# A change to a kernel

A Trainium2 kernel in raw Bass. Each change is traced through the code before it is run; then its result is given, and at the end why.

## The inputs

From the reference program:

~~~python
D_MODEL = 1024
BATCH = 1
SEQ = 256
DEPTH = 2
CHUNK = 64
N_BRANCH = 4
W_BRANCH = 512
LRU_HEADS = 8
LRU_BLOCK = W_BRANCH // LRU_HEADS
LRU_CONV = 4
LRU_C = 8.0
SWA_HEADS = 8
SWA_KV_HEADS = 2
SWA_HEAD_DIM = W_BRANCH // SWA_HEADS
SWA_WINDOW = 128
SWA_PREV_CHUNKS = SWA_WINDOW // CHUNK - 1
ROPE_THETA = 10000.0
MLSTM_HEADS = 4
MLSTM_HEAD_DIM = W_BRANCH // MLSTM_HEADS
CONV_WIDTH = 31
D_FF = 2816
FFN_RESIDUAL = 0.5
PLE_DIM = 256
N_NORMS = 4
LN_EPS = 1e-5
DEEPNORM_ALPHA = (2 * DEPTH) ** 0.25
DEEPNORM_BETA = (8 * DEPTH) ** -0.25
MASK_VALUE = -1e30
_COLS = (W_BRANCH, W_BRANCH,
         SWA_HEADS * SWA_HEAD_DIM, SWA_KV_HEADS * SWA_HEAD_DIM, SWA_KV_HEADS * SWA_HEAD_DIM,
         W_BRANCH, W_BRANCH, W_BRANCH, W_BRANCH, MLSTM_HEADS, MLSTM_HEADS,
         W_BRANCH, W_BRANCH,
         N_BRANCH * D_MODEL)
SPLIT_POINTS = tuple(int(c) for c in np.cumsum(_COLS)[:-1])
N_IN = int(sum(_COLS))
MLSTM_F_COL = SPLIT_POINTS[9]
~~~

The reference program's inputs, by name, type and shape:

~~~text
x: float32 [1, 256, 1024]
p: float32 [2, 1, 256, 256]
ln_g: float32 [2, 4, 1024]
ln_b: float32 [2, 4, 1024]
ffn_w_in: float32 [2, 2, 1024, 5632]
ffn_w_out: float32 [2, 2, 2816, 1024]
w_in: float32 [2, 1024, 8968]
b_in: float32 [2, 8968]
conv_w: float32 [2, 4, 512]
conv_b: float32 [2, 512]
w_rg: float32 [2, 2, 8, 64, 64]
b_rg: float32 [2, 2, 512]
lru_lambda: float32 [2, 512]
sinks: float32 [2, 8]
dw_w: float32 [2, 31, 512]
dw_b: float32 [2, 512]
cln_g: float32 [2, 512]
cln_b: float32 [2, 512]
w_br: float32 [2, 4, 512, 1024]
w_out: float32 [2, 1024, 1024]
ple_w: float32 [2, 256, 1024]
ple_gate_w: float32 [2, 1024, 1024]
ple_gate_b: float32 [2, 1024]
~~~

## The kernel

This version passes the check below. Parts that the changes do not touch are left out, as marked.

~~~python
from contextlib import ExitStack
import numpy as np
import concourse.bass as bass
from concourse import mybir
F32 = mybir.dt.float32
F32R = mybir.dt.float32r
ALU = mybir.AluOpType
ACT = mybir.ActivationFunctionType
AX_X = mybir.AxisListType.X
P = 128
DEPTH = 2
T = 256
TT = T // P
D = 1024
KD = D // P
DFF = 2816
NFF = DFF // 256
W = 512
KW = W // P
NB = 4
L = 64
NCH = T // L
PAD = L
TAPS = 31
LTAPS = 4
HEADS_C = 4
ALPHA = float((2 * DEPTH) ** 0.25)
# ... lines 28 to 51 left out
PC_DB, PC_CG, PC_CLB = 104, 108, 112
ROWS0 = 116
PC_DW = 116
PC_G = PC_DW + TAPS * KW
PC_B = PC_G + 32
PCN = PC_B + 32
# ... lines 58 to 79 left out
def build(nc, x, p, ln_g, ln_b, ffn_w_in, ffn_w_out, w_in, b_in, conv_w, conv_b, w_rg, b_rg,
# ... lines 81 to 83 left out
    with ctx:
        def sb(name, shape, dt=F32):
            return ctx.enter_context(nc.sbuf_tensor(name, shape, dt))
        def sem(name):
            return ctx.enter_context(nc.semaphore(name))
# ... lines 89 to 91 left out
        xtok = sb("xtok", [P, TT, D])
        big = sb("big", [P, 2176])
        r = big[:, 0:TT * D].rearrange("p (t d) -> p t d", t=TT)
        g_bc = sb("g_bc", [P, D])
        b_bc = sb("b_bc", [P, D])
        wide = sb("wide", [P, 2080])
        xT = wide[:, 0:KD * T].rearrange("p (k t) -> p k t", k=KD)
        xhi = sb("xhi", [P, KD, PAD + T], F32R)
        xlo = sb("xlo", [P, KD, PAD + T], F32R)
# ... lines 101 to 104 left out
        S = sb("S", [P, 8, 1024])
        kc = sb("kc", [P, K_N])
        pc = sb("pc", [P, DEPTH, PCN])
# ... lines 108 to 110 left out
        cvb = sb("cvb", [P, W])
# ... lines 112 to 116 left out
        rstd = sb("rstd", [P, TT])
        stats = sb("stats", [P, TT, 2, 6])
        mv = sb("mv", [P, TT, 2])
        lam4 = sb("lam4", [P, DEPTH, KW])
# ... lines 121 to 129 left out
        axp = wide[:, 0:KW * (T + LTAPS - 1)].rearrange("p (m t) -> p m t", m=KW)
        vext = wide[:, 1040:1040 + 1032].rearrange("p (s h e) -> p s h e", s=2, h=4)
        merged = xT
# ... lines 133 to 135 left out
        E1 = b_bc[:, 0:512].rearrange("p (h t) -> p h t", h=4)
# ... lines 137 to 140 left out
        kr = S[:, 3, 0:2 * (PAD + T)].rearrange("p (m t) -> p m t", m=2)
# ... lines 142 to 147 left out
        ps = ctx.enter_context(nc.psum_tensor("ps", [P, 8, 512], F32))
# ... lines 149 to 187 left out
        gb_in = sem("gb_in")
        gelu_made = sem("gelu_made")
        glu_made = sem("glu_made")
        h_made = sem("h_made")
        hc_T = sem("hc_T")
        hc_made = sem("hc_made")
        hhi_made = sem("hhi_made")
# ... lines 195 to 201 stand in the diff
        lay_in = sem("lay_in")
        mean_done = sem("mean_done")
        mhi_made = sem("mhi_made")
        mlo_made = sem("mlo_made")
        num_done = sem("num_done")
        om_made = sem("om_made")
        om_sqrt = sem("om_sqrt")
# ... lines 209 to 231 left out
        rows_in = [sem(f"rows_in{l}") for l in range(DEPTH)]
# ... lines 233 to 240 left out
        u_made = sem("u_made")
        var_made = sem("var_made")
        vec_step = sem("vec_step")
        vw_made = sem("vw_made")
        whi_made = sem("whi_made")
        wlo_made = sem("wlo_made")
# ... lines 247 to 253 stand in the diff
        z_made = sem("z_made")
        zs_made = sem("zs_made")
        phi = bhi[:, 0, 0:2, :]
        plo = blo[:, 0, 0:2, :]
        block = ctx.enter_context(nc.Block())
        @block.sync
        def _(sp):
            def chunk(c, src, shape, j=0):
                slot = c % RING
                if not (isinstance(j, int) and c < RING):
                    sp.wait_ge(wlo_made, RING * j + (c - RING + 1))
# ... lines 265 to 270 left out
                for u in range(2):
                    a = (slice(None), slice(None), u) if len(shape) == 3 else \
                        (slice(None), slice(u * shape[0] // 2, (u + 1) * shape[0] // 2))
                    sp.dma_start(dst[a], src[a]).then_inc(raw_full[slot], 16)
            def tiles(w, k0, kn, c0, cn):
                return w.rearrange("(k p) n -> p k n", p=P)[:, k0:k0 + kn, c0:c0 + cn]
            def ffn(c0, l, f):
# ... lines 278 to 286 left out
                with sp.Fori(1, NFF - 1) as j:
# ... lines 288 to 291 left out
            for t in range(TT):
                sp.dma_start(xtok[:, t, :], x[0, P * t:P * t + P, :]).then_inc(x_in, 16)
            sp.dma_start(kc[:, K_ID:K_ID + P], consts[:, K_ID:K_ID + P]).then_inc(ident_in, 16)
            for l in range(DEPTH):
                base = l * CHUNKS
                ffn(base + AT_FFN1, l, 0)
                for g, off in enumerate(GROUPS):
                    for kk in range(2):
# ... lines 300 to 302 left out
                        else:
                            chunk(c, tiles(w_in[l], 4 * kk, 4, off, W), (4, W))
                c = base + AT_STEP
                for n in ORDER:
                    for hf_ in range(2):
                        for kk in range(2):
                            chunk(c, tiles(w_in[l], 4 * kk, 4, GATES + n * D + hf_ * W, W), (4, W))
                            c += 1
                        chunk(c, tiles(w_br[l, n], 0, 4, hf_ * W, W), (4, W))
                        c += 1
                for kk in range(2):
                    for cg in range(2):
                        chunk(c, tiles(w_out[l], 4 * kk, 4, cg * W, W), (4, W))
                        c += 1
                ffn(base + AT_FFN2, l, 1)
                chunk(base + AT_PW, tiles(ple_w[l], 0, 2, 0, D), (2, D))
                c = base + AT_PG
                for kk in range(2):
# ... lines 321 to 330 stand in the diff
        def _(pool):
            step = [0]
            def link(ins):
                step[0] += 1
                ins.then_inc(pool_step, 1)
                pool.wait_ge(pool_step, step[0])
            def load_gb(l, i):
                for dst, src in ((g_bc, ln_g), (b_bc, ln_b)):
                    pool.dma_start(dst[:, :], src[l, i:i + 1, :].to_broadcast([P, D])).then_inc(gb_in, 16)
            def load_layer(l):
# ... lines 341 to 348 left out
                pool.dma_start(cvb[:, :], b_in[l:l + 1, C_V:C_V + W].to_broadcast([P, W])).then_inc(lay_in, 16)
                pool.dma_start(bvb[:, :], b_in[l:l + 1, B_V:B_V + P].to_broadcast([P, P])).then_inc(lay_in, 16)
                pool.dma_start(snk[:, :], sinks[l:l + 1, :].to_broadcast([P, 8])).then_inc(lay_in, 16)
            def convolution(l):
# ... lines 353 to 355 left out
                for k in range(TAPS):
                    if k == 0:
                        for m in range(n):
                            ins = nc.gpsimd.tensor_scalar(yc[:, m, :], gl[:, m, 0:T], pc[:, l, PC_DW + m:PC_DW + m + 1],
                                                          pc[:, l, PC_DB + m:PC_DB + m + 1], ALU.mult, ALU.add)
                    else:
                        prod = g_bc[:, 0:n * T].rearrange("p (m t) -> p m t", m=n)
                        for m in range(n):
                            w = PC_DW + KW * k + m
                            ins = nc.gpsimd.tensor_scalar(prod[:, m, :], gl[:, m, k:k + T], pc[:, l, w:w + 1], 0.0,
                                                          ALU.mult, ALU.add)
                        link(ins)
                        ins = nc.gpsimd.tensor_tensor(yc[:, 0:n, :], yc[:, 0:n, :], prod, ALU.add)
# ... lines 369 to 371 left out
            nc.gpsimd.memset(xhi[:, :, 0:PAD].bitcast(F32), 0.0)
            nc.gpsimd.memset(xlo[:, :, 0:PAD].bitcast(F32), 0.0)
            nc.gpsimd.memset(half[:, :], -0.5)
            nc.gpsimd.memset(ones_d[:, :], 1.0 / W)
            link(nc.gpsimd.memset(wbd[:, :, :], 0.0))
            for l in range(DEPTH):
# ... lines 378 to 399 left out
            for l in range(DEPTH):
                for i in range(4):
                    nn = 4 * l + i
                    for t in range(TT):
                        pool.wait_ge(var_made, 2 * nn + t + 1)
                        link(nc.gpsimd.tensor_scalar(rstd[:, t:t + 1], mv[:, t, 1:2], EPS, None, ALU.add))
                        nc.gpsimd.tensor_tensor(rstd[:, t:t + 1], rstd[:, t:t + 1], half[:, 0:1],
                                                ALU.pow).then_inc(rstd_made, 1)
                    if i == 1:
# ... lines 409 to 424 stand in the diff
                        load_gb((nn + 1) // 4, (nn + 1) % 4)
                    if i == 1:
                        if l + 1 < DEPTH:
                            load_layer(l + 1)
        @block.scalar
        def _(act):
            made = [0]
            step = [0]
            def link(ins):
                step[0] += 1
                ins.then_inc(act_step, 1)
                act.wait_ge(act_step, step[0])
            def hi(c, j=0, kv=False):
# ... lines 438 to 441 left out
                if kv:
                    src = raw[:, slot, 0:1024].rearrange("p (k n) -> p k n", k=4)
                    dst = whi[:, slot, 0:1536].rearrange("p (k n) -> p k n", k=4)
                    for h in range(2):
                        for u in range(2):
                            nc.scalar.copy(dst[:, :, 128 * h + 64 * u:128 * h + 64 * u + 64],
                                           src[:, :, 64 * h:64 * h + 64])
                    nc.scalar.copy(dst[:, :, 256:384], src[:, :, 128:256]).then_inc(whi_made, 1)
                else:
                    nc.scalar.copy(whi[:, slot, :], raw[:, slot, :]).then_inc(whi_made, 1)
            def his(upto, kv=()):
                while made[0] < min(upto, DEPTH * CHUNKS):
                    hi(made[0], kv=made[0] in kv)
                    made[0] += 1
            def ffn(c0, n0, middle=None):
                def group(n, c, par, j=0):
# ... lines 458 to 462 left out
                    nc.scalar.copy(hhi[:, par, :, :], hf[:, :, :]).then_inc(hhi_made, 1)
# ... lines 464 to 466 left out
                if middle is not None:
                    middle()
                with act.Fori(0, (NFF - 1) // 2) as j:
                    for u in range(2):
                        hi(c + 3 * u, 2 * j)
                        hi(c + 3 * u + 1, 2 * j)
# ... lines 473 to 491 stand in the diff
                                               func, bias=pc[:, l, col + m:col + m + 1])
                ins.then_inc(signal, 1)
            def flat(bank, n):
                return ps[:, bank:bank + n, :].rearrange("p a b -> p (a b)")
            his(1)
            split_x(0)
            for l in range(DEPTH):
                base = l * CHUNKS
                kv = (base + AT_STEP - 2, base + AT_STEP - 1)
                ffn(base + AT_FFN1, 2 * l * NFF)
# ... lines 502 to 508 stand in the diff
                def group(g):
                    his(base + AT_IN + 2 * g + 4, kv)
                    act.wait_ge(chunk_used, base + AT_IN + 2 * g + 2)
                    his(base + AT_IN + 2 * g + 5, kv)
                group(0)
                evac(l, sg, ACT.Sigmoid, bias_col(D_G), 0, sgd_made)
# ... lines 515 to 517 left out
                evac(l, axp[:, :, LTAPS - 1:], ACT.Identity, bias_col(A_X), 0, ax_made)
                act.wait_ge(f_abs, l + 1)
                nc.scalar.activation(S[0:4, 7, 768:1024], S[0:4, 7, 512:768], ACT.Exp, scale=-1.0).then_inc(f_exp, 1)
# ... lines 521 to 524 left out
                evac(l, s4(6), ACT.Identity, bias_col(C_Q), 0, cq_made)
# ... lines 526 to 530 left out
                for m in range(KW):
                    nc.scalar.activation(s4(5)[:, m, :], s4(3)[:, m, :], ACT.Exp, scale=lam4[:, l, m:m + 1])
                for m in range(KW):
                    ins = nc.scalar.activation(s4(0)[:, m, :], s4(3)[:, m, :], ACT.Tanh, scale=lam4[:, l, m:m + 1])
                ins.then_inc(a_made, 1)
                group(5)
                evac(l, s4(7), ACT.Identity, bias_col(C_K), 2, ck_made)
                act.wait_ge(om_made, l + 1)
                nc.scalar.activation(S[:, 0, :], S[:, 3, :], ACT.Sqrt, scale=-1.0).then_inc(om_sqrt, 1)
                act.wait_ge(e_arg, l + 1)
                nc.scalar.activation(S[:, 1, :], S[:, 1, :], ACT.Exp, scale=-1.0)
                nc.scalar.activation(b_bc[:, 0:512], b_bc[:, 0:512], ACT.Exp, scale=-1.0).then_inc(e_made, 1)
                nc.scalar.activation(emm[:, :, :], acol[:, 2:4, :], ACT.Exp, scale=-1.0).then_inc(emm_made, 1)
                group(6)
                act.wait_ge(bA_made, l + 1)
                nc.scalar.copy(bhi[:, 0, :, :], s4(5)).then_inc(bhi_made, 1)
# ... lines 547 to 550 left out
                evac(l, qraw, ACT.Identity, bias_col(B_Q), 0, bq_made)
                group(9)
                evac(l, qraw[:, 4:6, :], ACT.Identity, PC_K2, 2, bk_made, tiles=2)
                for s in range(8):
                    n = ORDER[s // 2]
                    if s == 4:
                        act.wait_ge(chunk_used, base + AT_STEP + 3 * s)
                        act.wait_ge(bD_made, l + 1)
                        nc.scalar.copy(bhi[:, 1, :, :], s4(1)).then_inc(bhi_made, 1)
                    his(base + AT_STEP + 3 * s + 4)
                    if s == 0:
                        act.wait_ge(bC_made, l + 1)
                        nc.scalar.copy(bhi[:, 1, :, :], s4(3)).then_inc(bhi_made, 1)
# ... lines 564 to 567 left out
                    evac(l, sg, ACT.Sigmoid, bias_col(GATES + n * D + (s % 2) * W), 0, sig_made)
                    if s == 1:
                        act.wait_ge(s_done, l + 1)
                        for pr in range(2):
                            ins = nc.scalar.activation(S[:, 6 + pr, :], flat(4 + 2 * pr, 2), ACT.Identity, scale=0.125)
# ... lines 573 to 579 left out
                    if s == 3:
# ... lines 581 to 583 left out
                        for m in range(KW):
                            ins = nc.scalar.activation(s4(1)[:, m, :], yc[:, m, :], ACT.Silu,
                                                       scale=pc[:, l, PC_CG + m:PC_CG + m + 1],
                                                       bias=pc[:, l, PC_CLB + m:PC_CLB + m + 1])
                        ins.then_inc(bD_made, 1)
                    if s == 4:
                        act.wait_ge(p_T, l + 1)
                        for pr in range(2):
                            ins = nc.scalar.copy(S[:, 4 + pr, :], flat(4 + 2 * pr, 2))
                        ins.then_inc(pt_made, 1)
                    if s == 5:
                        act.wait_ge(bB_made, l + 1)
                        nc.scalar.copy(bhi[:, 0, :, :], s4(2)).then_inc(bhi_made, 1)
                for h in range(2):
                    act.wait_ge(prod_made, 8 * l + 7 + h)
# ... lines 599 to 611 stand in the diff
                    z = S[:, 5 + t, W * c:W * c + W]
                    nc.scalar.activation(z, z, ACT.Sigmoid).then_inc(zs_made, 1)
                    if a == 0:
                        his(base + CHUNKS + 1)
                    if a == 2:
# ... lines 617 to 623 stand in the diff
            step = [0]
            def link(ins):
                step[0] += 1
                ins.then_inc(vec_step, 1)
                dve.wait_ge(vec_step, step[0])
            def lo(c, j=0, kv=False):
                slot = c % RING
                dve.wait_ge(whi_made, c + 1 + RING * j)
                if kv:
# ... lines 633 to 635 left out
                    for a, b, w in [(0, 0, 64), (64, 0, 64), (128, 64, 64), (192, 64, 64), (256, 128, 128)]:
                        ins = nc.vector.tensor_tensor(dst[:, :, a:a + w], src[:, :, b:b + w],
                                                      high[:, :, a:a + w].bitcast(F32), ALU.subtract)
                    ins.then_inc(wlo_made, 1)
                else:
                    nc.vector.tensor_tensor(wlo[:, slot, :], raw[:, slot, :], whi[:, slot, :].bitcast(F32),
                                            ALU.subtract).then_inc(wlo_made, 1)
            def los(upto, kv=()):
                while made[0] < min(upto, DEPTH * CHUNKS):
                    lo(made[0], kv=made[0] in kv)
                    made[0] += 1
            def ffn(c0, n0, middle=None):
                def group(n, par):
# ... lines 649 to 655 left out
                    nc.vector.tensor_tensor(hlo[:, par, :, :], hf[:, :, :], hhi[:, par, :, :].bitcast(F32),
                                            ALU.subtract).then_inc(hlo_made, 1)
                los(c0 + 4)
                c = made[0]
                group(n0, 0)
                if middle is not None:
                    middle()
                with dve.Fori(0, (NFF - 1) // 2) as j:
                    for u in range(2):
                        lo(c + 3 * u, 2 * j)
                        lo(c + 3 * u + 1, 2 * j)
# ... lines 667 to 689 stand in the diff
                nn = 4 * l + i
# ... lines 691 to 703 stand in the diff
                    if c == 1:
                        link(ins)
                        nc.vector.bn_aggr(mv[:, t, :], stats[:, t, :, :].rearrange("p a b -> p (a b)")).then_inc(var_made, 1)
                    if a == 2:
                        normalise(0)
# ... lines 709 to 715 stand in the diff
            def ffn_quarters(n, last_chunk):
                def make(a, t, c):
                    if a < 3:
                        dve.wait_ge(down_done, 3 * n + a + 1)
                    else:
                        dve.wait_ge(chunk_used, last_chunk + 1)
                    residual(t, c, ps[:, 4 + 2 * t + c, :])
                return [(t, c, lambda a=a, t=t, c=c: make(a, t, c)) for a, (t, c) in enumerate(BY_TOKENS)]
            def log1p(t, s, e, q, pl, between=None):
                link(nc.vector.tensor_scalar(s, e, 2.0, None, ALU.add))
# ... lines 726 to 729 left out
                if between is not None:
                    between()
                for k in (13, 11, 9, 7, 5, 3):
                    link(nc.vector.scalar_tensor_tensor(pl, pl, 1.0 / k, q, ALU.add, ALU.mult))
                link(nc.vector.scalar_tensor_tensor(t, pl, 1.0, s, ALU.add, ALU.mult))
            def conv_taps(l, k0, k1):
                m = KW - 1
                for k in range(k0, k1):
                    w = pc[:, l, PC_DW + KW * k + m:PC_DW + KW * k + m + 1]
                    src = gl[:, m, k:k + T]
                    if k == 0:
                        ins = nc.vector.tensor_scalar(yc[:, m, :], src, w, pc[:, l, PC_DB + m:PC_DB + m + 1],
                                                      ALU.mult, ALU.add)
                    else:
                        ins = nc.vector.scalar_tensor_tensor(yc[:, m, :], src, w, yc[:, m, :], ALU.mult, ALU.add)
# ... lines 745 to 748 left out
            def branch_low(slot, src, count):
                dve.wait_ge(bhi_made, count)
                nc.vector.tensor_tensor(blo[:, slot, :, :], src, bhi[:, slot, :, :].bitcast(F32),
                                        ALU.subtract).then_inc(blo_made, 1)
            def merged_low(l, h):
                dve.wait_ge(mhi_made, 2 * l + h + 1)
                nc.vector.tensor_tensor(xlo[:, 4 * h:4 * h + 4, PAD:PAD + T], merged[:, 4 * h:4 * h + 4, :],
                                        xhi[:, 4 * h:4 * h + 4, PAD:PAD + T].bitcast(F32),
                                        ALU.subtract).then_inc(mlo_made, 1)
                los(l * CHUNKS + AT_OUT + 2 + h)
            def parameters():
                for l in range(DEPTH):
                    dve.wait_ge(prow_T, l + 1)
                    nc.vector.tensor_copy(pc[:, l, 0:ROWS0], ps[:, 2 + l, 0:ROWS0])
                    nc.vector.tensor_copy(pc[:, l, ROWS0:PC_G], ps[:, 2 + l, P:P + TAPS * KW])
                    nc.vector.tensor_copy(pc[:, l, PC_G:PCN], ps[:, 2 + l, 2 * P:2 * P + 64]).then_inc(pc_made, 1)
            def decay_arguments():
                dve.wait_ge(pc_made, DEPTH)
                for l in range(DEPTH):
                    lam = pc[:, l, PC_LAM:PC_LAM + 4]
# ... lines 769 to 771 left out
                    if l + 1 < DEPTH:
                        link(ins)
                    else:
                        ins.then_inc(lam_abs, 1)
            def recurrence_rates():
                dve.wait_ge(lam_exp, 1)
                log1p(spt[:, 4, :], spt[:, 2, :], spt[:, 1, :], spt[:, 3, :], spt[:, 4, :])
                link(nc.vector.tensor_scalar(spt[:, 4, :], spt[:, 4, :], 2.0, None, ALU.mult))
                link(nc.vector.tensor_tensor(spt[:, 4, :], spt[:, 4, :], spt[:, 5, :], ALU.add))
# ... lines 781 to 787 stand in the diff
                ffn(base + AT_FFN1, 2 * l * NFF)
                los(base + AT_IN + 1)
                if l == 0:
                    parameters()
                norm(l, 0, ffn_quarters(2 * l, base + AT_IN - 1), base + AT_IN + 2)
                if l == 0:
                    decay_arguments()
                def group(g):
                    los(base + AT_IN + 2 * g + 4, kv)
                    dve.wait_ge(chunk_used, base + AT_IN + 2 * g + 2)
# ... lines 798 to 804 stand in the diff
                if l == 0:
                    recurrence_rates()
                los(base + AT_IN + 4, kv)
                rw = [S[0:4, 7, 256 * k:256 * k + 256] for k in range(4)]
                rt = [S[0:4, 6, 256 * k:256 * k + 256] for k in range(4)]
                group(1)
                dve.wait_ge(sgd_made, l + 1)
                for m in range(KW):
                    ins = nc.vector.scalar_tensor_tensor(
                        gl[:, m, TAPS - 1:], ps[:, 2 + m // 2, 256 * (m % 2):256 * (m % 2) + 256],
                        pc[:, l, bias_col(D_A) + m:bias_col(D_A) + m + 1], sg[:, m, :], ALU.add, ALU.mult)
# ... lines 816 to 820 left out
                nc.vector.tensor_scalar(rw[0], ps[0:4, 7, 0:256], bif[:, 0:1], None, ALU.add)
                link(nc.vector.tensor_scalar(rw[1], ps[0:4, 7, 256:512], bif[:, 1:2], None, ALU.add))
# ... lines 823 to 828 left out
                link(nc.vector.scalar_tensor_tensor(rw[1], rt[3], -2.0, rw[1], ALU.mult, ALU.add))
                link(nc.vector.tensor_tensor_scan(rt[0], kc[0:4, K_ONE:K_ONE + T], rw[1], 0.0, ALU.mult, ALU.add))
                link(nc.vector.tensor_tensor(rows[:, 0, :], rw[0], rt[0], ALU.subtract))
                link(nc.vector.tensor_tensor_scan(rows[:, 1, :], rows[:, 0, :], rows[:, 0, :], 0.0, ALU.max, ALU.max))
                nc.vector.tensor_tensor(rows[:, 2, :], rows[:, 1, :], rt[0], ALU.add).then_inc(rows_made, 1)
                group(3)
                dve.wait_ge(ax_made, l + 1)
                for k in range(LTAPS):
                    for m in range(KW):
                        u = s4(1)[:, m, :]
                        w = pc[:, l, PC_CW + KW * k + m:PC_CW + KW * k + m + 1]
                        if k == 0:
                            ins = nc.vector.tensor_scalar(u, axp[:, m, 0:T], w, pc[:, l, PC_CB + m:PC_CB + m + 1],
                                                          ALU.mult, ALU.add)
                        else:
                            ins = nc.vector.scalar_tensor_tensor(u, axp[:, m, k:k + T], w, u, ALU.mult, ALU.add)
# ... lines 845 to 854 left out
                nc.vector.scalar_tensor_tensor(S[:, 3, :], S[:, 3, :], 1.0, S[:, 0, :], ALU.add,
# ... lines 856 to 858 left out
                for h in range(4):
                    mt = ps[:, 5 + h // 2, 256 * (h % 2):256 * (h % 2) + 256]
                    nc.vector.tensor_scalar(E0[:, h, :], mt, acol[:, 0, h:h + 1], 0.0, ALU.subtract, ALU.max)
                    ins = nc.vector.tensor_scalar(E1[:, h, :], mt[:, P:T], acol[:, 1, h:h + 1], 0.0,
                                                  ALU.subtract, ALU.max)
                ins.then_inc(e_arg, 1)
                group(6)
                for t in range(TT):
                    ins = nc.vector.tensor_tensor(
                        vext[:, t, :, 0:P], ps[:, t, :].rearrange("p (h e) -> p h e", h=4),
                        cvb[:, :].rearrange("p (h e) -> p h e", h=4), ALU.add)
# ... lines 870 to 872 left out
                for m in range(KW):
                    ins = nc.vector.tensor_tensor_scan(s4(3)[:, m, :], s4(5)[:, m, :], s4(4)[:, m, :], 0.0,
                                                       ALU.mult, ALU.add)
# ... lines 876 to 907 left out
                nc.vector.tensor_tensor(vw[:, :, :], ps[:, 3, :].rearrange("p (c e) -> p c e", c=NCH),
                                        bvb[:, :].unsqueeze(1).to_broadcast([P, NCH, P]), ALU.add).then_inc(vw_made, 1)
                for s in range(8):
# ... lines 911 to 913 left out
                    if s == 0:
# ... lines 915 to 926 left out
                        nc.vector.memset(kr[:, :, 0:PAD], 0.0)
                        link(nc.vector.tensor_tensor(qraw, qraw, cos.to_broadcast([P, 6, T]), ALU.mult))
                        for g in range(2):
                            a, b = (q[:, 2 * g:2 * g + 2, :].rearrange("p h (c q) -> p c h q", c=NCH) for q in (qraw, qrot))
                            nc.vector.tensor_tensor(qr[:, g], a, b, ALU.add)
                        nc.vector.tensor_tensor(kr[:, :, PAD:], qraw[:, 4:6, :], qrot[:, 4:6, :], ALU.add).then_inc(rope_made, 1)
                    if s == 2:
# ... lines 934 to 946 left out
                        nc.vector.tensor_tensor(soft[:, 2, :], sk[:, :], soft[:, 1, :], ALU.subtract)
                        pf = S[:, 6:8, :].rearrange("p a (h j) -> p (a h) j", h=8)
                        nc.vector.tensor_tensor(pf, pf, soft[:, 1, :].unsqueeze(2).to_broadcast([P, 16, P]),
                                                ALU.subtract).then_inc(p_arg, 1)
# ... lines 951 to 954 left out
                        nc.vector.tensor_tensor(yc, yc, ps[:, 4, 0:256].unsqueeze(1).to_broadcast([P, KW, T]),
                                                ALU.subtract).then_inc(d_made, 1)
                    if s == 3:
                        dve.wait_ge(p_exp, l + 1)
                        link(nc.vector.tensor_reduce(soft[:, 0, :], pf, AX_X, ALU.add))
                        link(nc.vector.tensor_tensor(soft[:, 0, :], soft[:, 0, :], soft[:, 3, :], ALU.add))
# ... lines 961 to 965 left out
                        nc.vector.tensor_scalar(S[:, 1, 0:256], ps[:, 5, 0:256], EPS, None, ALU.add).then_inc(dvar_made, 1)
# ... lines 967 to 984 left out
                    else:
                        dve.wait_ge(prod_made, 8 * l + s)
                        link(nc.vector.tensor_tensor(S[:, 3, :], br, S[:, 0, :], ALU.mult))
                        nc.vector.tensor_tensor(half_m, half_m, S[:, 3, :], ALU.add).then_inc(prod_made, 1)
# ... lines 989 to 998 left out
                def embed():
# ... lines 1000 to 1003 left out
                    nc.vector.tensor_tensor(plo, pT.rearrange("p (k t) -> p k t", k=2), phi.bitcast(F32),
                                            ALU.subtract).then_inc(plo_made, 1)
# ... lines 1006 to 1010 left out
                def gate(a):
# ... lines 1012 to 1016 left out
                    nc.vector.tensor_tensor(S[:, 5 + t, W * c:W * c + W], ps[:, 2 + 2 * t + c, :],
                                            S[:, 4, W * c:W * c + W], ALU.add).then_inc(z_made, 1)
                def embedded(a, t, c):
                    if a == 0:
                        gate(0)
                    if a < 3:
                        gate(a + 1)
                    if a == 0:
                        los(base + CHUNKS + 1)
                    e = S[:, 5 + t, W * c:W * c + W]
                    dve.wait_ge(zs_made, 4 * l + a + 1)
                    link(nc.vector.tensor_tensor(e, e, ps[:, 6 * t + c, :], ALU.mult))
# ... lines 1029 to 1040 stand in the diff
            def mm3(dst, a_hi, a_lo, b_hi, b_lo, start, stop):
                nc.tensor.matmul(dst, a_hi, b_hi, start=start, stop=False, skip_group_check=True)
                nc.tensor.matmul(dst, a_hi, b_lo, start=False, stop=False, skip_group_check=True)
                return nc.tensor.matmul(dst, a_lo, b_hi, start=False, stop=stop, skip_group_check=True)
            def weights(c, k, n):
                slot = c % RING
                return [w[:, slot, 0:k * n].rearrange("p (k n) -> p k n", k=k) for w in (whi, wlo)]
# ... lines 1048 to 1051 left out
            def x_high(n, k):
                pe.wait_ge(xhi_made, 4 * n + k // 2 + 1)
            def fresh_chunk(c, kk, n, cols, banks, first, last, signal=None):
# ... lines 1055 to 1063 left out
                for m in range(4):
# ... lines 1065 to 1069 left out
                    if m == 1 and signal is not None:
                        ins.then_inc(signal, 1)
                ins.then_inc(chunk_used, 1)
            def cm_chunk(c, kk, bank, bh, bl, first=True, last=True, fresh=None):
                if fresh is not None:
                    slot = c % RING
                    fresh_chunk(c, kk, fresh, lambda w, k, m: w[:, slot, W * k + P * m:W * k + P * m + P],
# ... lines 1077 to 1080 left out
                w, v = weights(c, 4, W)
# ... lines 1082 to 1088 left out
            def tm_chunk(c, kk, kn, bank, cgs, ah, al, first, last, signal=None):
                w, v = weights(c, kn, W * len(cgs))
                for t in range(TT):
                    for i, cg in enumerate(cgs):
                        for k in range(kn):
                            ins = mm3(ps[:, bank + 2 * t + cg, :],
                                      ah(kk + k)[:, P * t:P * t + P], al(kk + k)[:, P * t:P * t + P],
                                      w[:, k, W * i:W * i + W], v[:, k, W * i:W * i + W],
                                      start=first and k == 0, stop=last and k == kn - 1)
                        if (t, cg) != (1, 1) and signal is not None:
                            ins.then_inc(signal, 1)
                ins.then_inc(chunk_used, 1)
            def tm_one(c, kk, bank, cg, signal=None, fresh=None):
                chunk_ready(c)
                w, v = weights(c, 4, W)
                for t in range(TT):
                    if t == 1 and fresh is not None:
# ... lines 1106 to 1110 left out
                    if t == 0 and signal is not None:
                        ins.then_inc(signal, 1)
                ins.then_inc(chunk_used, 1)
            def ffn(c0, n0, version, middle=None, late=None):
                def gate_up(n, c, j=0, fresh=False):
                    if fresh:
                        if n > 0:
                            pe.wait_ge(h_made, 2 * n)
                        for kk in range(2):
                            slot = (c + kk) % RING
                            fresh_chunk(c + kk, kk, version,
                                        lambda w, k, m: w[:, slot, W * k + 256 * (m % 2) + P * (m // 2):
                                                          W * k + 256 * (m % 2) + P * (m // 2) + P],
# ... lines 1124 to 1147 left out
                if middle is not None:
# ... lines 1149 to 1153 left out
                        gate_up(2 * j + (n0 + 2 + u), c0 + 5 + 3 * u, 2 * j)
                        down(2 * j + (n0 + 1 + u), c0 + 7 + 3 * u, (1 + u) % 2, False, False, 2 * j)
                if late is not None:
                    late()
                gate_up(n0 + NFF - 1, c0 + 3 * (NFF - 1) - 1)
                down(n0 + NFF - 2, c0 + 3 * (NFF - 1) + 1, (NFF - 2) % 2, False, False)
                down(n0 + NFF - 1, c0 + FFN_CHUNKS - 1, (NFF - 1) % 2, False, True, signal=down_done)
# ... lines 1161 to 1168 stand in the diff
                                                  src[:, t, P * k:P * k + P], ident)
                        if t == 1 and k % 2 == 1:
                            ins.then_inc(xhat_T, 1)
            def parameters():
                for l in range(DEPTH):
                    prow = S[:, 2 + 3 * l:5 + 3 * l, 0:P]
                    pe.wait_ge(rows_in[l], 256)
# ... lines 1176 to 1180 left out
            pe.wait_ge(ident_in, 16)
            pe.wait_ge(x_in, 32)
            turn_x(0, xtok)
            for l in range(DEPTH):
                base = l * CHUNKS
                nn = 4 * l
# ... lines 1187 to 1193 stand in the diff
                    off = GROUPS[g]
                    bank = 2 * (g % 2)
                    if out_by[g] is not None:
                        pe.wait_ge(*out_by[g])
                    for kk in range(2):
                        c = base + AT_IN + 2 * g + kk
                        if off == C_V:
                            chunk_ready(c)
                            w, v = weights(c, 4, W)
                            for t in range(TT):
# ... lines 1204 to 1208 left out
                        elif off == "kv":
# ... lines 1210 to 1216 left out
                            for ch in range(NCH):
                                for k in range(4):
                                    ins = mm3(ps[:, bank + 1, P * ch:P * ch + P],
                                              xhi[:, 4 * kk + k, L * ch:L * ch + P], xlo[:, 4 * kk + k, L * ch:L * ch + P],
                                              w[:, k, 256:384], v[:, k, 256:384],
                                              start=kk == 0 and ch == 0 and k == 0, stop=kk == 1 and k == 3)
                            ins.then_inc(chunk_used, 1)
                        else:
                            cm_chunk(c, kk, bank, xh, xl, first=kk == 0, last=kk == 1,
                                     fresh=nn + 1 if g == 0 else None)
                def mm(dst, a, b, start=True, stop=True):
# ... lines 1228 to 1233 stand in the diff
                                 start=k == 0, stop=k == KD - 1)
                ins.then_inc(if_done, 1)
                group(1)
                pe.wait_ge(ifc_made, l + 1)
                for g in range(2):
                    for t in range(TT):
                        ins = nc.tensor.transpose(ps[0:4, 7, 256 * g + P * t:256 * g + P * t + P],
# ... lines 1241 to 1255 left out
                for t in range(TT):
# ... lines 1257 to 1274 left out
                for t in range(TT):
# ... lines 1276 to 1283 left out
                for h in range(4):
                    for t in range(TT):
# ... lines 1286 to 1345 left out
                        pe.wait_ge(vw_made, l + 1)
                    else:
                        pe.wait_ge(prod_made, 8 * l + s)
                    slot = (0, 1, 1, 0)[s // 2]
                    cm_chunk(base + AT_STEP + 3 * s + 2, 0, 2, bhi[:, slot, :, :], blo[:, slot, :, :])
                for kk in range(2):
# ... lines 1352 to 1358 stand in the diff
                        for t in range(TT):
                            ins = nc.tensor.transpose(ps[:, 2, 256 * k + P * t:256 * k + P * t + P],
                                                      S[:, 3, 256 * t + P * k:256 * t + P * k + P], ident)
                    ins.then_inc(p_turned, 1)
                ffn(base + AT_FFN2, (2 * l + 1) * NFF, nn + 2, middle=embedding_input)
                def embedding(t):
                    w, v = weights(base + AT_PW, 2, D)
                    for cg in range(2):
                        for k in range(2):
                            ins = mm3(ps[:, 6 * t + cg, :], phi[:, k, P * t:P * t + P], plo[:, k, P * t:P * t + P],
                                      w[:, k, W * cg:W * cg + W], v[:, k, W * cg:W * cg + W], start=k == 0, stop=k == 1)
                    return ins
                chunk_ready(base + AT_PW)
# ... lines 1372 to 1378 stand in the diff
                        if kk == 0:
                            x_ready(nn + 3, 2)
# ... lines 1381 to 1387 stand in the diff
def kernel(**inputs):
    import concourse.bacc as bacc
    from concourse.bass_utils import run_bass_kernel_spmd
    nc = bacc.Bacc("TRN2", target_bir_lowering=False, num_devices=1)
    arrays = {f"in_{n}": np.ascontiguousarray(inputs[n]) for n in _INS}
    arrays["in_consts"] = constants()
# ... lines 1394 to 1399 left out
~~~

## The check

Each version is built for the chip and then run in the instruction-level simulator with its race detector on. The run must end, and the outputs must be finite and agree with the reference within bounds. A version can fail by a data race, a semaphore race, a deadlock, NaN or inf, wrong values, a read of memory that it has not written, or a refusal by the build. The simulator fills memory that was never written with NaN and refuses most reads of bytes that still belong to an earlier tile.

## Change 1, to the kernel above

~~~diff
--- before.py
+++ after.py
@@ -195,7 +195,6 @@
         hlo_made = sem("hlo_made")
         if_done = sem("if_done")
         kq_done = sem("kq_done")
-        last_made = sem("last_made")
         lam_abs = sem("lam_abs")
         lam_exp = sem("lam_exp")
         lam_made = sem("lam_made")
@@ -247,7 +246,6 @@
         xT_made = sem("xT_made")
         x_in = sem("x_in")
         xhat_T = sem("xhat_T")
-        xhat_made = sem("xhat_made")
         xhi_made = sem("xhi_made")
         xlo_made = sem("xlo_made")
         xtok_made = sem("xtok_made")
@@ -321,10 +319,10 @@
                     for cg in range(2):
                         chunk(c, tiles(ple_gate_w[l], 4 * kk, 4, cg * W, W), (4, W))
                         c += 1
-            sp.wait_ge(xtok_made, 8 * DEPTH - 1)
+            sp.wait_ge(xtok_made, 16 * DEPTH - 2)
             sp.dma_start(out[0, 0:P, :], xtok[:, 0, :]).then_inc(out_done, 16)
             for h in range(2):
-                sp.wait_ge(last_made, h + 1)
+                sp.wait_ge(xtok_made, 16 * DEPTH - 1 + h)
                 sp.dma_start(out[0, P:T, W * h:W * h + W], xtok[:, 1, W * h:W * h + W]).then_inc(out_done, 16)
             sp.wait_ge(out_done, 48)
         @block.gpsimd
@@ -409,16 +407,10 @@
                         pool.dma_start(S[:, 3, 0:512].rearrange("p (t d) -> p t d", t=TT),
                                        p[l, 0].rearrange("(t p) d -> p t d", p=P)).then_inc(p_in, 16)
                         pool.dma_start(S[:, 4, :], ple_gate_b[l:l + 1, :].to_broadcast([P, D])).then_inc(pb_in, 16)
-                    pool.wait_ge(gb_in, 32 * (nn + 1))
-                    for t in range(TT if nn < 4 * DEPTH - 1 else 1):
-                        pool.wait_ge(xhat_made, 3 * nn + 2 * t + 1)
-                        link(nc.gpsimd.tensor_tensor(xtok[:, t, :], r[:, t, :], g_bc[:, :], ALU.mult))
-                        ins = nc.gpsimd.tensor_tensor(xtok[:, t, :], xtok[:, t, :], b_bc[:, :], ALU.add)
-                        ins.then_inc(xtok_made, 1)
                     if i == 0:
                         convolution(l)
                     if nn < 4 * DEPTH - 1:
-                        pool.wait_ge(xtok_made, 2 * (nn + 1))
+                        pool.wait_ge(xtok_made, 4 * (nn + 1))
                         if i == 0:
                             pool.wait_ge(conv_made, l + 1)
                             pool.wait_ge(sc_made, l + 1)
@@ -473,19 +465,13 @@
                         group(2 * j + (n0 + 1 + u), c0 + 3 + 3 * u, (1 + u) % 2, 2 * j)
                         hi(c + 3 * u + 2, 2 * j)
                 made[0] += FFN_CHUNKS - 3
-            def split_x(n, l=None, i=None):
+            def split_x(n, whole=False):
                 for b in range(4):
                     act.wait_ge(xhat_T, 4 * n + b + 1)
-                    if l is None:
-                        ins = nc.scalar.copy(xhi[:, 2 * b:2 * b + 2, PAD:PAD + T],
-                                             ps[:, 2 + b, :].rearrange("p (k t) -> p k t", k=2))
-                    else:
-                        for k in (2 * b, 2 * b + 1):
-                            g = PC_G + 8 * i + k
-                            ins = nc.scalar.activation(xhi[:, k, PAD:PAD + T],
-                                                       ps[:, 2 + b, 256 * (k % 2):256 * (k % 2) + 256], ACT.Identity,
-                                                       scale=pc[:, l, g:g + 1], bias=pc[:, l, g + 32:g + 33])
-                    ins.then_inc(xhi_made, 1)
+                    half_x = ps[:, 2 + b, :].rearrange("p (k t) -> p k t", k=2)
+                    nc.scalar.copy(xhi[:, 2 * b:2 * b + 2, PAD:PAD + T], half_x).then_inc(xhi_made, 1)
+                    if whole:
+                        nc.scalar.copy(xT[:, 2 * b:2 * b + 2, :], half_x).then_inc(xT_made, 1)
             def evac(l, dst, func, col, bank, signal, tiles=KW):
                 for m in range(tiles):
                     ins = nc.scalar.activation(dst[:, m, :], ps[:, bank + m // 2, 256 * (m % 2):256 * (m % 2) + 256],
@@ -502,7 +488,7 @@
                 his(base + AT_IN + 3)
                 if l == 0:
                     act.wait_ge(pc_made, DEPTH)
-                split_x(4 * l + 1, l, 0)
+                split_x(4 * l + 1, whole=True)
                 if l == 0:
                     act.wait_ge(lam_abs, 1)
                     nc.scalar.activation(spt[:, 1, :], spt[:, 0, :], ACT.Exp, scale=-1.0).then_inc(lam_exp, 1)
@@ -599,13 +585,13 @@
                     nc.scalar.copy(xhi[:, 4 * h:4 * h + 4, PAD:PAD + T], merged[:, 4 * h:4 * h + 4, :]).then_inc(mhi_made, 1)
                     his(base + AT_OUT + 2 + h)
                 his(base + AT_FFN2 + 3)
-                split_x(4 * l + 2, l, 1)
+                split_x(4 * l + 2)
                 def embed():
                     act.wait_ge(pT_made, l + 1)
                     nc.scalar.copy(phi, S[:, 3, 512:1024].rearrange("p (k t) -> p k t", k=2)).then_inc(phi_made, 1)
                 ffn(base + AT_FFN2, (2 * l + 1) * NFF, embed)
                 his(base + AT_PW + 3)
-                split_x(4 * l + 3, l, 2)
+                split_x(4 * l + 3)
                 his(base + CHUNKS)
                 for a, (t, c) in enumerate(BY_COLUMNS):
                     act.wait_ge(z_made, 4 * l + a + 1)
@@ -617,7 +603,7 @@
                         his(base + CHUNKS + 2)
                 if l + 1 < DEPTH:
                     his(base + CHUNKS + 3)
-                    split_x(4 * l + 4, l, 3)
+                    split_x(4 * l + 4)
         @block.vector
         def _(dve):
             made = [0]
@@ -667,23 +653,13 @@
                         group(2 * j + (n0 + 1 + u), (1 + u) % 2)
                         lo(c + 3 * u + 2, 2 * j)
                 made[0] += FFN_CHUNKS - 3
-            def make_xT(n, l=None, i=None):
-                def low(b):
-                    nc.vector.tensor_tensor(xlo[:, 2 * b:2 * b + 2, PAD:PAD + T], xT[:, 2 * b:2 * b + 2, :],
+            def make_low(n):
+                for b in range(4):
+                    dve.wait_ge(xhi_made, 4 * n + b + 1)
+                    nc.vector.tensor_tensor(xlo[:, 2 * b:2 * b + 2, PAD:PAD + T],
+                                            ps[:, 2 + b, :].rearrange("p (k t) -> p k t", k=2),
                                             xhi[:, 2 * b:2 * b + 2, PAD:PAD + T].bitcast(F32),
                                             ALU.subtract).then_inc(xlo_made, 1)
-                for b in range(4):
-                    dve.wait_ge(xhi_made, 4 * n + b + 1)
-                    if l is None:
-                        ins = nc.vector.tensor_copy(wide[:, W * b:W * b + W], ps[:, 2 + b, :])
-                    else:
-                        for k in (2 * b, 2 * b + 1):
-                            g = PC_G + 8 * i + k
-                            ins = nc.vector.tensor_scalar(xT[:, k, :], ps[:, 2 + b, 256 * (k % 2):256 * (k % 2) + 256],
-                                                          pc[:, l, g:g + 1], pc[:, l, g + 32:g + 33], ALU.mult, ALU.add)
-                    ins.then_inc(xT_made, 1)
-                    dve.wait_ge(xT_made, 4 * n + b + 1)
-                    low(b)
             def half_of(a, t, c):
                 return a[:, t, W * c:W * c + W]
             def norm(l, i, quarters, upto):
@@ -691,13 +667,19 @@
                 if nn == 0:
                     dve.wait_ge(x_in, 32)
                 else:
-                    dve.wait_ge(xtok_made, 2 * nn)
+                    dve.wait_ge(xtok_made, 4 * nn)
                 def normalise(t):
+                    dve.wait_ge(gb_in, 32 * (nn + 1))
+                    dve.wait_ge(var_made, 2 * nn + t + 1)
+                    for c in range(2):
+                        ins = nc.vector.scalar_tensor_tensor(half_of(r, t, c), half_of(r, t, c), mv[:, t, 0:1],
+                                                             g_bc[:, W * c:W * c + W], ALU.subtract, ALU.mult)
+                        link(ins)
                     dve.wait_ge(rstd_made, 2 * nn + t + 1)
-                    for c in range(1 + t):
-                        part = r[:, t, :] if t == 0 else half_of(r, t, c)
-                        nc.vector.tensor_scalar(part, part, mv[:, t, 0:1], rstd[:, t:t + 1],
-                                                ALU.subtract, ALU.mult).then_inc(xhat_made, 1)
+                    for c in range(2):
+                        nc.vector.scalar_tensor_tensor(half_of(xtok, t, c), half_of(r, t, c), rstd[:, t:t + 1],
+                                                       b_bc[:, W * c:W * c + W], ALU.mult,
+                                                       ALU.add).then_inc(xtok_made, 1)
                 for a, (t, c, make) in enumerate(quarters):
                     make()
                     ins = nc.vector.bn_stats(stats[:, t, c, :], half_of(r, t, c))
@@ -709,7 +691,7 @@
                 normalise(1)
                 los(upto)
                 if nn < 4 * DEPTH - 1:
-                    make_xT(nn + 1, l, i)
+                    make_low(nn + 1)
             def residual(t, c, acc):
                 link(nc.vector.scalar_tensor_tensor(half_of(r, t, c), half_of(xtok, t, c), ALPHA, acc,
                                                     ALU.mult, ALU.add))
@@ -781,7 +763,7 @@
                 nc.vector.tensor_scalar(lam4[:, :, :].rearrange("p l m -> p (l m)"), spt[:, 4, :], -8.0, None,
                                         ALU.mult).then_inc(lam_made, 1)
             los(1)
-            make_xT(0)
+            make_low(0)
             for l in range(DEPTH):
                 base = l * CHUNKS
                 kv = (base + AT_STEP - 2, base + AT_STEP - 1)
@@ -798,7 +780,7 @@
                 los(base + AT_IN + 3, kv)
                 dve.wait_ge(if_done, l + 1)
                 nc.vector.tensor_copy(ifc[:, :], ps[:, 6, 0:16]).then_inc(ifc_made, 1)
-                dve.wait_ge(xtok_made, 2 * (4 * l + 1))
+                dve.wait_ge(xtok_made, 4 * (4 * l + 1))
                 nc.vector.memset(gl[:, :, 0:TAPS - 1], 0.0)
                 nc.vector.memset(axp[:, :, 0:LTAPS - 1], 0.0)
                 nc.vector.memset(vext[:, :, :, P:P + 1], 1.0).then_inc(pads_made, 1)
@@ -1029,12 +1011,6 @@
                     residual(t, c, e)
                 norm(l, 3, [(t, c, lambda a=a, t=t, c=c: embedded(a, t, c)) for a, (t, c) in enumerate(BY_COLUMNS)],
                      base + CHUNKS + 2)
-            dve.wait_ge(gb_in, 32 * 4 * DEPTH)
-            for c in range(2):
-                dve.wait_ge(xhat_made, 12 * DEPTH - 1 + c)
-                link(nc.vector.tensor_tensor(half_of(xtok, 1, c), half_of(r, 1, c), g_bc[:, W * c:W * c + W], ALU.mult))
-                nc.vector.tensor_tensor(half_of(xtok, 1, c), half_of(xtok, 1, c), b_bc[:, W * c:W * c + W],
-                                        ALU.add).then_inc(last_made, 1)
         @block.tensor
         def _(pe):
             xh, xl = xhi[:, :, PAD:PAD + T], xlo[:, :, PAD:PAD + T]
@@ -1161,8 +1137,8 @@
             def turn_x(n, src):
                 for t in range(TT):
                     for k in range(KD):
-                        if n > 0 and (k == 0 or t == 1 and k == 4):
-                            pe.wait_ge(xhat_made, 3 * (n - 1) + 1 + t + (k > 0))
+                        if n > 0 and k % 4 == 0:
+                            pe.wait_ge(xtok_made, 4 * (n - 1) + 2 * t + 1 + k // 4)
                         if n > 0 and n % 4 == 0 and t == 0 and k == 4:
                             pe.wait_ge(z_made, n)
                         ins = nc.tensor.transpose(ps[:, 2 + k // 2, 256 * (k % 2) + P * t:256 * (k % 2) + P * t + P],
@@ -1187,7 +1163,7 @@
                 ffn(base + AT_FFN1, 2 * l * NFF, nn, late=parameters if l == 0 else None)
                 if l == 0:
                     pe.wait_ge(pc_made, DEPTH)
-                turn_x(nn + 1, r)
+                turn_x(nn + 1, xtok)
                 out_by = [None, None, (sgd_made, l + 1), (glu_made, l + 1), (ax_made, l + 1), (gelu_made, l + 1),
                           (cq_made, l + 1), (ck_made, l + 1), (cv_made, l + 1), (co_made, l + 1)]
                 def group(g):
@@ -1228,6 +1204,7 @@
                     return nc.tensor.matmul(dst, a, b, start=start, stop=stop, skip_group_check=True)
                 group(0)
                 pe.wait_ge(lay_in, 112 * (l + 1))
+                pe.wait_ge(xT_made, 4 * (l + 1))
                 for t in range(TT):
                     for k in range(KD):
                         ins = mm(ps[:, 6, 8 * t:8 * t + 8], xT[:, k, P * t:P * t + P], wif[:, k, :],
@@ -1352,7 +1329,7 @@
                     pe.wait_ge(mlo_made, 2 * l + kk + 1)
                     for cg in range(2):
                         tm_one(base + AT_OUT + 2 * kk + cg, kk, 4, cg, mix_done if kk == 1 else None)
-                turn_x(nn + 2, r)
+                turn_x(nn + 2, xtok)
                 def embedding_input():
                     pe.wait_ge(p_in, 16 * (l + 1))
                     for k in range(2):
@@ -1372,7 +1349,7 @@
                 pe.wait_ge(plo_made, l + 1)
                 pe.wait_ge(h_made, 2 * (2 * l + 2) * NFF)
                 embedding(0)
-                turn_x(nn + 3, r)
+                turn_x(nn + 3, xtok)
                 embedding(1).then_inc(chunk_used, 1)
                 for kk in range(2):
                     for cg in range(2):
@@ -1381,7 +1358,7 @@
                         tm_one(base + AT_PG + 2 * kk + cg, kk, 2, cg, pg_done if kk == 1 else None,
                                fresh=(nn + 3, 4 + 2 * cg) if kk == 0 else None)
                 if l + 1 < DEPTH:
-                    turn_x(nn + 4, r)
+                    turn_x(nn + 4, xtok)
 _INS = ["x", "p", "ln_g", "ln_b", "ffn_w_in", "ffn_w_out", "w_in", "b_in", "conv_w", "conv_b", "w_rg",
         "b_rg", "lru_lambda", "sinks", "dw_w", "dw_b", "cln_g", "cln_b", "w_br", "w_out", "ple_w",
         "ple_gate_w", "ple_gate_b"]
~~~

### Trace

1. The hunks in order.
- Semaphores `last_made` and `xhat_made` are removed.
- SP: the output DMAs wait on `xtok_made` at 30, 31, 32.
- Pool: the gain/bias block and its waits on `gb_in` and `xhat_made` go; the wait before `load_gb` becomes `4 * (nn + 1)`.
- ACT `split_x`: a plain copy of PSUM banks 2..5 into `xhi`; with `whole`, a second copy into `xT`, counted on `xT_made`. Only the call `4 * l + 1` has `whole=True`.
- DVE `make_low`: `xlo` = PSUM minus `xhi`; no write of `xT`, no `xT_made`.
- DVE `norm`: waits `4 * nn`; `normalise` writes `r`, then `xtok`, four increments per norm.
- The pad memsets wait `4 * (4 * l + 1)`; the DVE tail block goes.
- PE: `turn_x` reads `xtok` and waits on `xtok_made`; a new wait on `xT_made` stands before the `wif` matmuls.

2. Counts of `xtok_made`. Norm nn gives 4nn+1..4nn+4 in the order (t0,c0), (t0,c1), (t1,c0), (t1,c1), all from DVE; 8 norms end at 32. `turn_x(1)` waits 1, 2, 3, 4 at (t0,k0), (t0,k4), (t1,k0), (t1,k4); k 0..3 read columns 0..511, half c0. `turn_x(4)` waits 13..16, norm 3. `turn_x(7)` waits 25..28, norm 6. SP's 30 closes token tile 0 of norm 7, and 31, 32 close the halves of tile 1. Each wait matches its producer.

3. Arithmetic and hazards inside `normalise`. The result is ((r − mean)·g)·rstd + b, the same product reordered. `mv` is covered by `dve.wait_ge(var_made, 2 * nn + t + 1)`, `r` by `link(ins)`, `rstd` by `rstd_made`, `g_bc`/`b_bc` by `gb_in`. The old `xtok` half was read by `residual`, which is linked. Each operation has two SBUF tensors and a pointer scalar, all starting at partition 0, which is legal on DVE.

4. Can `load_gb` or `convolution` overwrite `g_bc` early? `load_gb` follows `pool.wait_ge(xtok_made, 4 * (nn + 1))`. `convolution` writes `prod = g_bc[...]` and no longer follows Pool's own use of the gain. It reads `gl`, whose pads are set after `dve.wait_ge(xtok_made, 4 * (4 * l + 1))` and whose body is written later still. Its opening waits, lines 353 to 355, are left out. No deadlock arises on `gb_in`: Pool loads for nn+1 after count 4(nn+1), which needs only the load for nn.

5. PSUM banks 2..5 in `split_x` without `whole` (n = 0, 2, 3, 4). ACT reads bank 2+b and increments `xhi_made`; DVE reads the bank after `dve.wait_ge(xhi_made, 4 * n + b + 1)`, while ACT has moved to bank 3+b. `xhat_T` for bank b fires at t = 1, k = 2b+1, the last transpose into it. The two readers never share a bank at once here.

6. The same with `whole=True`, n = 1, b = 0. ACT issues:
- `nc.scalar.copy(xhi[...], half_x).then_inc(xhi_made, 1)`, taking `xhi_made` to 5;
- `nc.scalar.copy(xT[...], half_x).then_inc(xT_made, 1)`, a second read of `ps[:, 2, :]`.

DVE in `make_low(1)` waits `xhi_made >= 5` and then reads `ps[:, 2 + b, :]`, bank 2, all 128 partitions. Is that read ordered against ACT's second copy? `make_low` holds no wait on `xT_made`; its only waiter is now PE. ACT's second copy waits on nothing from DVE. Both become ready when the first copy completes. DVE reaches `make_low(1)` after `normalise(1)` and `los(upto)`, about the time the transposes finish, so overlap is likely; the lack of ordering holds on every schedule. The Trainium skill, "PSUM — Partial Sum Buffer", states that two engines on one bank and quadrant at once raise `PSUM_COLLISION`, a ScalarE read with a VectorE read included, and that colliding readers get wrong data. The old code was serial: ACT read once, then DVE read after `xhi_made`. The conflict repeats for b = 1, 2, 3 (counts 6, 7, 8; banks 3, 4, 5) and in layer 1 at n = 5 (counts 21..24). This is a bank conflict that no printed line closes.

7. PE's reuse of those banks. `group(1)` has `bank = 2`, `out_by[1]` is `None`, and it writes banks 2 and 3. ACT's `xT` copies are finished by then: `pe.wait_ge(xT_made, 4 * (l + 1))` precedes it, with counts 4 and 8. `group(0)` writes banks 0 and 1 only. DVE's reads end at `xlo_made`, which formerly followed the PSUM read through `xT_made` and now sits on the read itself; that ordering is kept.

8. The write of `xT` by ACT into `wide`. In layer 0 it is the first write of `wide[:, 0:2048]`, all eight k over b = 0..3, before the read at `xT[:, k, P * t:P * t + P]`. In layer 1 the last earlier readers of `merged` are ACT's `mhi_made` copy and DVE's `merged_low`; PE waited on `mlo_made` before later `turn_x` calls, and ACT waits on `xhat_T`. That chain closes it. The memsets on `axp` and `vext` overwrite `wide` after `dve.wait_ge(if_done, l + 1)`, which follows PE's wait on `xT_made` and its reads. At n ≠ 4l+1 no printed line reads `xT`; the FFN uses `xhi`/`xlo`.

9. PE now reads `xtok`. The next write is `normalise` of norm n; DVE has passed `make_low(n)`, whose wait on `xhi_made` 4n+4 follows `xhat_T` 4n+4, the last transpose. The Trainium skill, "TensorE: Matmul & The Clock Gate", states that matmuls complete in program order, so all reads of `xtok` are done. For norm 0, `make_low(0)` plays the same part. `r` aliases `big`, which `gl` appears to share; its memset waits for the last read of `r` at count 4(4l+1).

10. The waits removed with the blocks. Pool's wait on `gb_in` moved to DVE. The removed `dve.wait_ge(xT_made, ...)` guarded a DVE write that no longer exists. ACT no longer reads `pc` in `split_x`. The subtraction with one PSUM input and one SBUF input into `xlo` is legal. No memory is added.

11. Weighing. Counts, values and buffer reuse close in steps 2, 3, 5, 7, 8 and 9; step 4 rests partly on lines left out and gives no finding. Step 6 is certain in ordering terms: ACT's copy into `xT` and DVE's subtraction in `make_low(1)` read PSUM bank 2 with no semaphore between them, first met after the first norm of layer 0. The forecast is a failure as a data race of the PSUM bank conflict kind; the remaining doubt is whether the detector counts a read against a read.

Verdict before the run: it fails with a data race (chance of passing: 17 in 100).

### Result

The version failed with a data race.

~~~text
PsumBankConflict: PSUM bank conflict (core 0): DVE READ(ps) and the earlier Activation READ(ps) both use PSUM bank 2, partitions 0-31, and nothing orders them: the earlier instruction is Activation instruction #75 and engine DVE is only synchronized with Activation instructions through #74.
Prior Instruction I-1296 : ACT TensorCopy out=[dt.float32@wide_set:[[2080, 128], [1, 512]]] in=[dt.float32@ps_set+1024:[[4096, 128], [1, 512]]]  update:S[xT_made]++1
Current Instruction I-2408 : DVE TensorTensor wait:S[xhi_made]>=5 out=[dt.float32r@xlo_set+64:[[2560, 128], [320, 2], [1, 256]]] in=[dt.float32@ps_set+1024:[[4096, 128], [1, 512]], dt.float32@xhi_set+64:[[2560, 128], [320, 2], [1, 256]]] op=AluOpType.subtract  update:S[xlo_made]++1
~~~

## Trying a fix

Step 6 found this: Activation #75, I-1296, is the `xT` copy, and I-2408 waits only `xhi_made` >= 5, which covers #74. One cure is for `xhi_made` to follow ACT's last read of the bank. Issuing the `xT` copy first does that for all four banks and both layers without a new wait.

~~~diff
--- before.py
+++ after.py
@@ -470,7 +470,7 @@
                     act.wait_ge(xhat_T, 4 * n + b + 1)
                     half_x = ps[:, 2 + b, :].rearrange("p (k t) -> p k t", k=2)
-                    nc.scalar.copy(xhi[:, 2 * b:2 * b + 2, PAD:PAD + T], half_x).then_inc(xhi_made, 1)
                     if whole:
                         nc.scalar.copy(xT[:, 2 * b:2 * b + 2, :], half_x).then_inc(xT_made, 1)
+                    nc.scalar.copy(xhi[:, 2 * b:2 * b + 2, PAD:PAD + T], half_x).then_inc(xhi_made, 1)
             def evac(l, dst, func, col, bank, signal, tiles=KW):
                 for m in range(tiles):
~~~

ACT completes in order, so `xhi_made` at 5 to 8 and 21 to 24 now covers both ACT reads before DVE subtracts. Counts, values and memory stay the same, and PE keeps its `xT_made` wait for `xT`. No new wait can deadlock. The remaining risk is a second fault hidden so far, most likely around `g_bc`, `gl` or `wide`, where some lines are left out; the printed orderings there appear to close. Chance of passing: 87 in 100.

The patched version passed the check.

The pass bears out the swap: no race shows in either layer (not run on a chip). It cures the fault and keeps the whole change. At n = 1 and 5 `xhi_made` now also follows ACT's `xT` copy, so all that waits for it, PE's `x_high` waits included, is ordered after that copy too. Those waits need only `xhi`, so a DVE wait on `xT_made` in `make_low` for n = 1 and 5 would be another place to mend; no run tested it.

## Why change 1 failed

The rule is in the Trainium skill, "PSUM — Partial Sum Buffer": two engines must not access one bank and quadrant at once, reads included. In the kernel before the change `xhi_made` sat on ACT's last read of each bank, which protected DVE's read.

A chip would be harmed where the reads overlap: that page reports `PSUM_COLLISION` and wrong data for colliding readers (not run on a chip).

The trace in hindsight. Step 6 decided it. One phrase there is false: "ACT read once". For n ≥ 1 the old `split_x` issued two activations per bank, with `xhi_made` on the second; the ordering claimed still held. Step 5's list of n is short: `split_x` runs without `whole` at n = 6 and 7 too, and its reasoning holds there as well.

The result settles step 11's doubt: the detector counts a read against a read. The repeats at counts 6, 7, 8 and 21..24 are the same fault, removed in the patched version; the message names only the first.

Step 4 rested on left-out waits of `convolution`, step 7 on PE waits for `xlo_made` that are not printed, step 9 on a guess that `gl` shares `big`. The patched version keeps that code, so the simulator found no fault there; it does not show whether `gl` shares `big`.

To carry over. When a change adds an access to a PSUM bank on one engine, check that it is ordered against every other engine's access to the same bank and quadrant. Where one semaphore alone releases the other engine, the last access that it must cover has to come no later than its increment; a further wait on that last access serves as well. Two reads from different engines conflict too.
